# A change to a kernel

A Trainium2 kernel in raw Bass. Each change is traced through the code before it is run; then its result is given, and at the end why.

## The inputs

From the reference program:

~~~python
D_MODEL = 1024
BATCH = 1
SEQ = 512
DEPTH = 2
N_MIXERS = 2
HEAD_DIM = 64
A_Q_HEADS = 12
A_KV_HEADS = 4
A_GROUP = A_Q_HEADS // A_KV_HEADS
WINDOW = 128
BLOCK = 128
SPAN = BLOCK + 2 * WINDOW
B_HEADS = 12
GRID_W = 64
NB_ROWS_MAX = 8
NB_COLS = 16
MEM_HEADS = 4
MEM_LEN = 256
N_BUCKETS = 32
MAX_DISTANCE = 128
D_FF = -(-8 * D_MODEL // (3 * 256)) * 256
RMS_EPS = 1e-6
A_IN = (A_Q_HEADS + 2 * A_KV_HEADS + MEM_HEADS) * HEAD_DIM
B_IN = (3 * B_HEADS + MEM_HEADS) * HEAD_DIM
MIX_WIDTH = (A_Q_HEADS + MEM_HEADS) * HEAD_DIM
NEG = -1e30
DEPTH_2 = 1
DIL_GROUPS = ((128, 1), (512, 4), (2048, 16))
DIL_HEADS_PER_GROUP = 4
N_DIL_HEADS = DIL_HEADS_PER_GROUP * len(DIL_GROUPS)
N_SB_HEADS = 8
DIL_WIDTH = N_DIL_HEADS * HEAD_DIM
DIL_OUT_WIDTH = DIL_HEADS_PER_GROUP * HEAD_DIM
SB_WIDTH = N_SB_HEADS * HEAD_DIM
D_FF_2 = 4 * D_MODEL
NEG_INF = -1e30
IN_COLS = 3 * DIL_WIDTH + 3 * SB_WIDTH + 2 * D_MODEL
_drawn_inputs = setup_inputs
def setup_inputs(seed=0):
    out = dict(first_inputs(seed))
    for name, value in second_inputs(seed + 1).items():
        if name != "x":
            out[name + "_2"] = value
    return out
def setup_inputs(seed=0):
    import zlib
    import numpy as np
    out = dict(_drawn_inputs(seed))
    spreads = {}
    factors = {'sink_a': 8.0,
     'norm_mix_g_2': 8.0,
     'b_gate_2': 8.0,
     'norm_mlp_g_2': 5.097,
     'norm_final_g_2': 2.895}
    for name, (base, spread) in spreads.items():
        noise = np.random.default_rng([zlib.crc32(name.encode()), seed]).standard_normal(out[name].shape)
        drawn = base * np.exp(spread * noise) if base else spread * noise
        out[name] = __import__('jax').numpy.asarray(drawn.astype(out[name].dtype))
    for name, factor in factors.items():
        out[name] = (out[name] * factor).astype(out[name].dtype)
    return out
~~~

## The kernel

This version passes the check below. Parts that the changes do not touch are left out, as marked.

~~~python
import math
from contextlib import ExitStack
import numpy as np
import concourse.bass as bass
from concourse import mybir
P = 128
D = 1024
S = 512
DC = D // P
HD = 64
MEM = 256
FF = 2816
FC = FF // P
# ... lines 14 to 19 left out
G_MIX_PRE, G_MIX_POST, G_MEM, G_FFN_PRE, G_FFN_POST = (16 * n for n in range(5))
G_MIX2, G_MLP2, G_FINAL, G_BIAS = 80, 88, 96, 104
N_GAINS = 120
class Stage:
    def __init__(self, tiles, width=S, stair=False):
        self.tiles, self.width, self.stair = tiles, width, stair
    def after(self, k):
        return self.tiles[k][-1][0] + 1
def program(nc, t, out):
# ... lines 29 to 34 left out
    def tiles_of(w, n, first=0):
        return [[(unit(w[first + i], DC), 0, DC)] for i in range(n)]
    def value_units(w, groups):
        return [[unit(w[g][half], DC) for half in range(2)] for g in range(groups)]
# ... lines 39 to 42 left out
    proj, mem_k, mem_v, v_in, w_out, gate_up, down = [], [], [], [], [], [], []
    for layer in range(2):
        proj.append(Stage(tiles_of((t["w_qk_a"], t["w_qk_b"])[layer], (10, 14)[layer]), stair=True))
        if layer == 0:
            mem_k.append(Stage(tiles_of(t["w_mem_k"][0], 2), MEM))
            mem_v.append(value_units(t["w_mem_v"][0], 1))
        if layer == 0:
# ... lines 50 to 58 stand in the diff
    proj_dil = Stage(tiles_of(t["w_qk_dil"], 12), stair=True)
    v_dil = value_units(t["w_v_dil"], 1) + [wide_values(t["w_v_dil_wide"])]
    proj_sb = Stage(tiles_of(t["w_qk_sb"], 8))
    v_sb = value_units(t["w_v_sb"], 2)
    gates_sb = Stage([tiles_of(t["w_gates"], 1, 2 * q + 1)[0] for q in range(DC)])
# ... lines 64 to 70 left out
    N_UNITS = len(units)
    with ExitStack() as ctx:
        at = [(nc.sbuf_base + 31) // 32 * 32]
        def place(name, shape, dt=F32, offset=None):
            size = 4 * int(np.prod(shape[1:]))
            if offset is None:
                offset = at[0]
                at[0] += (size + 31) // 32 * 32
            return nc.alloc_sbuf_tensor_at(name, shape, dt, offset=offset)
        xT = place("xT", [P, DC, S])
        h_hi = place("h_hi", [P, DC, S], F32R)
        x_moved = place("x_moved", [P, DC, S], F32, at[0] - 4 * DC * S)
        h_lo_at = at[0]
        h_lo = place("h_lo", [P, DC, S], F32R)
        f_in_h = place("f_in_h", [P, DC, S], F32, h_lo_at)
# ... lines 86 to 90 left out
        K = 1024
        a_hi = place("a_hi", [P, FC, S], F32R)
        a_lo = place("a_lo", [P, FC, S], F32R)
        low, high = big, big + 44 * K
# ... lines 95 to 108 left out
        L_lo = place("L_lo", [P, 1280], F32R, low + 21 * K)
        ident_r = place("ident_r", [P, P], F32R, low + 26 * K)
        sb_key = place("sb_key", [P, S], F32, low + 29 * K)
        memT = place("memT", [P, DC, MEM], F32, high + 20 * K)
        hc_hi = place("hc_hi", [P, DC, S], F32R, high + 12 * K)
# ... lines 114 to 119 stand in the diff
        sq_x = place("sq_x", [P, DC, S], F32, low + 8 * K)
        sq_mem = place("sq_mem", [P, DC, MEM], F32, low + 28 * K)
        bias_at = at[0]
# ... lines 123 to 132 stand in the diff
        pts_dil = [pt_dil[:, i, :] for i in range(4)]
        bias_dil = [bias_dil0, bias_dil1]
        pts_short = [pt_short[:, i, :] for i in range(4)]
        sq_sum = place("sq_sum", [P, S])
        sum_lo = place("sum_lo", [P, S], F32R, at[0] - 4 * S)
        sum_hi = place("sum_hi", [P, S], F32R, bias_at + 8 * K)
        rstd = place("rstd", [P, S])
        rstd_mem = place("rstd_mem", [P, MEM])
# ... lines 141 to 147 stand in the diff
        neg_tri = place("neg_tri", [P, P], F32R)
        neg_ones = place("neg_ones", [P, P], F32R)
        unseen = place("unseen", [P, P], F32R)
        zero_bias = place("zero_bias", [P, MEM])
# ... lines 152 to 163 left out
        ps = [ctx.enter_context(nc.psum_tensor(f"bank{i}", [P, 512], F32)) for i in range(8)]
        def sem(name):
            return ctx.enter_context(nc.semaphore(name))
        w_loaded = [sem(f"w_loaded{i}") for i in range(4)]
        w_rest_loaded, w_rest_hi, w_rest_split = sem("w_rest_loaded"), sem("w_rest_hi"), sem("w_rest_split")
        w_hi_done, w_split, unit_done = sem("w_hi_done"), sem("w_split"), sem("unit_done")
        acc_read_act, merged = sem("acc_read_act"), sem("merged")
# ... lines 171 to 175 left out
        ln_done, rstd_done, col_ready, col_read = sem("ln_done"), sem("rstd_done"), sem("col_ready"), sem("col_read")
        h_hi_done, h_ready = sem("h_hi_done"), sem("h_ready")
# ... lines 178 to 180 left out
        acc_read_dve = sem("acc_read_dve")
        act_done, prod_done, a_hi_done, a_ready = sem("act_done"), sem("prod_done"), sem("a_hi_done"), sem("a_ready")
        table_mm, table_set, table_out = sem("table_mm"), sem("table_set"), sem("table_out")
        bias_in = [sem(f"bias_in{i}") for i in range(4)]
        bias_set, masks_in, x_turned = sem("bias_set"), sem("masks_in"), sem("x_turned")
        s_ready, s_masked, p_exp = sem("s_ready"), sem("s_masked"), sem("p_exp")
        den_done, rden_done, p_ready = sem("den_done"), sem("rden_done"), sem("p_ready")
        t_ready, pt_copied, pv_done = sem("t_ready"), sem("pt_copied"), sem("pv_done")
        o_hi_done, o_ready = sem("o_hi_done"), sem("o_ready")
        z_ready, z_abs, e_done, l_done = sem("z_ready"), sem("z_abs"), sem("e_done"), sem("l_done")
# ... lines 191 to 196 stand in the diff
        def reordered(layer, dst, src):
            if layer == 0:
                return dst.rearrange("p (q r) -> p r q", q=GRID), src.rearrange("p (r q) -> p r q", q=GRID)
            return dst.rearrange("p (r q) -> p q r", q=GRID), src.rearrange("p (q r) -> p q r", q=GRID)
# ... lines 201 to 217 left out
        def bank_of(st, side, k):
            new, old = 4 * (side % 2), 4 * ((side + 1) % 2)
# ... lines 220 to 322 left out
        STICK = {0: (0, 0, 0), 1: (1, 0, 512), 3: (1, 384, 896), 2: (2, 0, 1024)}
# ... lines 324 to 326 left out
        def _(sp):
            def load(u):
                src, chunks = units[u]
                if u >= 4:
                    sp.wait_ge(unit_done, u - 3)
                sp.dma_start(slot(w_raw, u), src.rearrange("p c j -> p (c j)")).then_inc(w_loaded[u % 4], 16)
            def load_x(part):
                cs = slice(2 * part, 2 * part + 2)
# ... lines 335 to 346 left out
            sp.dma_start(memT[:, :, :], t["memT"]).then_inc(mem_in, 16)
            sp.dma_start(one_hot[:, :], t["one_hot"]).then_inc(table_in, 16)
            sp.dma_start(table[:, :], t["t5_table"]).then_inc(table_in, 16)
            sp.dma_start(window[:, :], t["window"]).then_inc(table_in, 16)
            sp.dma_start(ident[:, :], t["ident"]).then_inc(consts_in, 16)
# ... lines 352 to 358 stand in the diff
                sp.dma_start(out[:, c, :], y_buf[:, c, :]).then_inc(y_out, 16)
            sp.wait_ge(y_out, 16 * DC)
        @block.gpsimd
        def _(pool):
# ... lines 363 to 376 left out
            def sum_kept(n, kept, width):
                pool.wait_ge(sq_summed, n)
                for c in range(1, DC):
                    pool.wait_ge(sq_done, DC * n + c + 1)
                    first = kept[:, 0, :] if c == 1 else sq_sum[:, :width]
# ... lines 382 to 401 left out
            def biases(phase):
# ... lines 403 to 409 left out
                for pair in range(len(through)):
# ... lines 411 to 426 left out
                    if phase == 1:
                        for half in range(2):
# ... lines 429 to 431 left out
                            for dst, src in ((slice(256, 448), slice(64, 256)), (slice(448, 640), slice(0, 192)),
# ... lines 433 to 435 left out
                                nc.gpsimd.tensor_tensor(bias_grid[:, slot, dst], table_of[:, src],
                                                        grid_masks[:, dst], ALU.add).then_inc(bias_set, 1)
            for layer in range(2):
                if layer:
                    pool.dma_start(grid_masks[:, :], t["grid_masks"]).then_inc(masks_in, 16)
# ... lines 441 to 450 stand in the diff
            split_sum(10, S)
            sum_streamed(11)
        @block.scalar
        def _(act):
# ... lines 455 to 463 left out
            def dense(st, read=lambda k, acc, done: None, early=0):
                for k in range(len(st.tiles)):
                    for u, _, _ in st.tiles[k]:
                        hi_to(u + 3)
                    if k == len(st.tiles) - 1:
                        hi_to(st.after(k) + 1 + early)
                    read(k, bank_of(st, side[0], k), st.after(k))
                side[0] += 1
            def values(groups, read):
                for g, us in enumerate(groups):
                    for u in us:
                        hi_to(u + 3)
                    act.wait_ge(unit_done, us[-1] + 1)
                    read(g, [ps[4 * (side[0] % 2) + kt] for kt in range(4)], width=128 * len(us))
                    side[0] += 1
            def values_by_tile(us, tiles, g, read):
                def ready(kt):
                    if kt < tiles - 1:
                        parts[0] += 1
                        act.wait_ge(v_part, parts[0])
                    else:
                        act.wait_ge(unit_done, us[-1] + 1)
# ... lines 486 to 496 left out
            def statistic(n, dst, acc, width=S):
                act.wait_ge(sq_summed, n + 1)
                if n_dve[0]:
                    act.wait_ge(acc_read_dve, n_dve[0])
                if n_x[0]:
                    act.wait_ge(x_ready, n_x[0])
                nc.scalar.activation(dst[:, :width], acc[:, :width], ACT.Ln, bias=eps[:, 0:1],
                                     scale=(-1.0 if n in kept_stats else 1.0) / D).then_inc(ln_done, 1)
                act.wait_ge(ln_done, n + 1)
                nc.scalar.activation(dst[:, :width], dst[:, :width], ACT.Exp, scale=-0.5).then_inc(rstd_done, 1)
            def turn_x(layer, c):
                dst, src = reordered(layer, x_moved[:, c, :], xT[:, c, :])
                nc.scalar.copy(dst, src).then_inc(x_turned, 1)
            def read_f(n, f, at_, gain, turned_layer=None):
                def read(k, acc, done):
                    act.wait_ge(unit_done, done)
                    square_streamed(n, k, acc[:, :])
                    if k < 4:
                        nc.scalar.activation(f[:, at_ + k, :], acc[:, :], ACT.Copy,
                                             scale=gains[:, gain + k:gain + k + 1]).then_inc(acc_read_act, 1)
# ... lines 517 to 523 stand in the diff
                    lead(c, xT[:, c, :], h_hi[:, c, :], gain)
                    if c < 2:
                        act.wait_ge(sq_summed, n)
# ... lines 527 to 532 stand in the diff
                    if k == k_at:
                        cols[0] += 1
                        act.wait_ge(col_ready, cols[0])
                        nc.scalar.activation(dst[:, :n], ps[4 * ((side[0] + 1) % 2)][:, :n], ACT.Copy).then_inc(col_read, 1)
                return read
# ... lines 538 to 576 left out
            def softmax(phase, o_hi, beside=None, last_values=None, read=None):
                steps = attention[phase]
                n = len(steps)
                if last_values:
                    hi_to(last_values[1] + 1)
                for s in range(n + S_LAG_V):
                    if s == 2 and last_values:
                        values_by_tile(last_values, *read)
                    if phase < 2:
                        if 0 <= s - S_LAG_T < n:
                            copy_turned(phase, s - S_LAG_T, steps)
                        if s < n:
                            exps(phase, s, steps[s])
                        if 0 <= s - S_LAG_V < n:
                            copy_output(phase, s - S_LAG_V, steps, o_hi)
                        if last_values and s >= n:
                            hi_to(last_values[1] + 2 + s - n)
                    else:
                        if s < n:
                            exps(phase, s, steps[s])
                        if s < len(beside.tiles) + 1:
                            hi_to(beside.tiles[0][0][0] + s + 3)
                        if 0 <= s - S_LAG_V < n:
                            copy_output(phase, s - S_LAG_V, steps, o_hi)
                        if 0 <= s - S_LAG_T < n:
                            copy_turned(phase, s - S_LAG_T, steps)
                pv[0] += n
# ... lines 604 to 627 left out
            statistic(0, rstd, ps[4])
            act.wait_ge(consts_in, 64)
            act.wait_ge(mem_in, 16)
# ... lines 631 to 649 stand in the diff
                    for half in range(2):
                        tile, to = (kt + half, 1 - half) if 0 < kt + half < 4 else (0, half)
                        nc.scalar.activation(v_buf[rows(to), tile, 256 * g:256 * g + width], accs[kt][rows(half), :width],
                                             ACT.Copy, scale=col[rows(half), kt:kt + 1]).then_inc(acc_read_act, 1)
            def read_gate(k, acc, done):
                p, pair = k // 2 % 2, k // 2
                if k % 2 == 0:
                    act.wait_ge(acc_read_dve, n_dve[0] + k + 1)
# ... lines 658 to 661 left out
            for layer in range(2):
                if layer == 0:
                    turned_read = columns(9, col, 4)
                    def read_first(k, acc, done):
# ... lines 666 to 669 left out
                        turned_read(k, acc, done)
                        if k == 9:
                            cols[0] += 1
                            nc.scalar.activation(col_mem[:, :], ps[4][:, 8:10], ACT.Copy).then_inc(col_read, 1)
# ... lines 674 to 680 stand in the diff
                else:
# ... lines 682 to 691 stand in the diff
                for inner in range(2):
                    n = 2 + 4 * layer + 2 * inner
                    act.wait_ge(sq_summed, n)
# ... lines 695 to 703 stand in the diff
                    statistic(n + 1, rstd, ps[4 * ((side[0] + 1) % 2)])
                    if inner:
# ... lines 706 to 814 left out
        def _(dve):
            ahead, side = [0], [0]
            n_h, n_prod, n_a, n_dve, n_silu, n_td, n_x = [0], [0], [0], [0], [0], [0], [0]
            def lo_to(u):
                while ahead[0] <= min(u, N_UNITS - 1):
                    v = ahead[0]
                    dve.wait_ge(w_hi_done, v + 1)
# ... lines 822 to 832 stand in the diff
            def values(groups):
                for us in groups:
                    for u in us:
                        lo_to(u + 3)
                side[0] += len(groups)
            def trail(c, src, dst_hi, dst_lo, gain):
                dve.wait_ge(h_hi_done, n_h[0] + c + 1)
                nc.vector.scalar_tensor_tensor(dst_lo, src, gains[:, gain + c:gain + c + 1], dst_hi.bitcast(F32),
                                               ALU.mult, ALU.subtract).then_inc(h_ready, 1)
            def add_normed(n, f, at_, f_side, post, pre, turned_layer=None):
# ... lines 843 to 846 left out
                def scale(c):
# ... lines 848 to 861 left out
                dve.wait_ge(rstd_done, n + 1)
                for c in range(2):
# ... lines 864 to 869 stand in the diff
                        add(c + 2)
                n_td[0] += DC
                n_h[0] += DC
            def read_qk(q_tiles, dst):
                def read(k, acc, done):
                    dve.wait_ge(unit_done, done)
                    scale = HD ** -0.5 if k in q_tiles else 1.0
                    nc.vector.scalar_tensor_tensor(dst(k), acc[:, :], scale, rstd[:, :], ALU.mult,
                                                   ALU.mult).then_inc(acc_read_dve, 1)
                return read
            def softmax(phase, o_hi, o_lo, beside=None, read=None, last_values=None):
# ... lines 881 to 884 left out
                def output_remainder(d):
# ... lines 886 to 890 left out
                    dst, src = o_lo[:, st.pair, :], bank_in(phase, 6 + st.pair_no % 2)[:, :]
                    lead = o_hi[:, st.pair, :].bitcast(F32)
                    if phase == 2:
                        lead = unclassed(lead, src)[0]
                        dst, src = unclassed(dst, src)
# ... lines 896 to 979 left out
            def read_proj_a(k, acc, done):
                if k == 0:
                    dve.wait_ge(rstd_done, 1)
                if 6 <= k < 8:
                    dve.wait_ge(unit_done, done)
                    for kv in range(2):
                        for half in range(2):
                            nc.vector.tensor_tensor(k_buf[rows(half), 2 * (k - 6) + kv, :], acc[rows(kv), :],
                                                    rstd[rows(kv), :], ALU.mult).then_inc(acc_read_dve, 1)
                else:
                    read_qk(range(10), lambda k: q_buf[:, k if k < 6 else k - 2, :])(k, acc, done)
            def read_proj_b(k, acc, done):
                if k == 0:
# ... lines 993 to 1005 stand in the diff
                dst, of = reordered(layer, (act_out, raw)[k % 2][:, p, :], acc[:, :])
                nc.vector.tensor_tensor(dst, of, reordered(layer, raw[:, p, :], rstd[:, :])[1],
                                        ALU.mult).then_inc(acc_read_dve, 1)
                if k % 2:
                    dve.wait_ge(acc_read_dve, n_dve[0] + k + 1)
                    dve.wait_ge(act_done, n_silu[0] + pair + 1)
                    nc.vector.tensor_tensor(raw[:, p, :], raw[:, p, :], act_out[:, p, :], ALU.mult).then_inc(prod_done, 1)
                    dve.wait_ge(a_hi_done, n_a[0] + pair + 1)
                    nc.vector.tensor_tensor(a_lo[:, pair, :], raw[:, p, :], a_hi[:, pair, :].bitcast(F32),
                                            ALU.subtract).then_inc(a_ready, 1)
            for layer in range(2):
# ... lines 1017 to 1039 stand in the diff
                n_dve[0] += 2 * FC
# ... lines 1041 to 1048 stand in the diff
            def read_dilated(k, acc, done):
                dve.wait_ge(unit_done, done)
                dst, src, root = q_buf[:, k, :] if k < 6 else k2_buf[:, k - 6, :], acc[:, :], rstd[:, :]
                scale = HD ** -0.5 if k < 6 else 1.0
                def write(of, part, roots):
                    nc.vector.scalar_tensor_tensor(of, part, scale, roots, ALU.mult, ALU.mult).then_inc(acc_read_dve, 1)
# ... lines 1055 to 1167 left out
        def _(pe):
# ... lines 1169 to 1185 left out
            def end_side(act=0, dve=0, x=0, lent=0):
                borrowed[0] = n_dve[0] + lent if lent else 0
                n_act[0] += act
                n_dve[0] += dve
                n_x[0] += x
                freed.append((n_act[0], n_dve[0], n_x[0]))
                side[0] += 1
            def chunk_order(st):
                if not st.stair:
                    plain = [(k, i, c) for k, tile in enumerate(st.tiles) for i, (_, _, m) in enumerate(tile)
                             for c in range(m)]
                    if st is w_out2:
# ... lines 1198 to 1204 stand in the diff
                    if c == 0:
                        pe.wait_ge(w_hi_done, u + 1)
                    mm(acc, w_hi[:, u % 4, cols], rhs(c)[0], start=c == 0, stop=False)
                    if c == 0:
                        pe.wait_ge(w_split, u + 1)
                    mm(acc, w_lo[:, u % 4, cols], rhs(c)[0], start=False, stop=False)
                def remainder(k, c):
                    u = st.tiles[k][0][0]
                    acc, cols = bank_of(st, side[0], k)[:, :], slice(P * c, P * c + P)
                    last = mm(acc, w_hi[:, u % 4, cols], rhs(c)[1], start=False, stop=c == DC - 1)
# ... lines 1215 to 1246 left out
                for c in range(3 if opening else 0, DC):
# ... lines 1248 to 1254 left out
                    if c >= 2:
                        whole(2, c - 2)
# ... lines 1257 to 1262 stand in the diff
                wait_reads(freed[-2])
# ... lines 1264 to 1274 stand in the diff
                    u, first, m = st.tiles[k][i]
                    if i == 0 and c == 0 and bank_before(st, k) >= 0:
                        s, n = reads(bank_before(st, k))
                        pe.wait_ge(s, n)
                    if c == 0:
                        pe.wait_ge(w_split, u + 1)
                    chunk = first + c
                    if k == 0:
                        wait_rhs(chunk)
                    hi, lo = rhs(chunk) if st is not gates or k % 3 == 0 else (o2_hi[:, chunk, :], o2_lo[:, chunk, :])
                    acc = bank_of(st, side[0], k)[:, :st.width]
                    cols = slice(P * c, P * c + P)
                    w1, w2 = w_hi[:, u % 4, cols], w_lo[:, u % 4, cols]
                    start, end = i == 0 and c == 0, i == len(st.tiles[k]) - 1 and c == m - 1
                    mm(acc, w1, hi, start=start, stop=False)
                    mm(acc, w1, lo, start=False, stop=False)
                    last = mm(acc, w2, hi, start=False, stop=end)
# ... lines 1292 to 1310 left out
            def reads_of(sem_, base, counts=None):
                return lambda k: (sem_, base + (k + 1 if counts is None else sum(counts[:k + 1])))
# ... lines 1313 to 1361 left out
            def values(groups, hi, lo, tiles, reads=1):
                for us in groups:
                    begin_side()
                    for half in range(2):
                        values_half(us, half, hi, lo, tiles)
                    end_side(act=reads * tiles)
            def add_seven(n, acc):
                def add():
                    if n_norm[0]:
                        pe.wait_ge(ln_done, n_norm[0])
                    pe.wait_ge(sq_pooled, stat_count(n + 1))
                    mm(acc[:, :], ones[:, :], sq_sum[:, :], start=True, stop=False)
                return add
            def add_last(n, acc):
                pe.wait_ge(sq_done, DC * (n + 1))
                mm(acc[:, :], ones[:, :], sq[:, 1, :], start=False, stop=True).then_inc(sq_summed, 1)
                n_norm[0] += 1
            def add_all(n, acc, width=S):
                def add():
                    if n_norm[0]:
                        pe.wait_ge(ln_done, n_norm[0])
                    pe.wait_ge(masks_rounded, 3)
                    pe.wait_ge(sum_split, kept_stats.index(n) + 1)
                    mm(acc[:, :width], neg_ones[:, :], sum_hi[:, :width], start=True, stop=False)
                    mm(acc[:, :width], neg_ones[:, :], sum_lo[:, :width], start=False, stop=True).then_inc(sq_summed, 1)
                    n_norm[0] += 1
                return add
# ... lines 1389 to 1531 left out
            def mh(c):
# ... lines 1533 to 1536 left out
            for layer in range(2):
                n = 5 * layer
                old = 4 * ((side[0] + 1) % 2)
                if layer == 0:
                    n_h[0] += DC
                counts = [1] * 6 + [4] * 2 + [1] * 2 if layer == 0 else [1] * 14
                def turn_both():
                    pe.wait_ge(rstd_done, 2)
                    pe.wait_ge(consts_in, 64)
                    turn_rms(0, rstd, 4, ps[old])()
                    turn_rms(1, rstd_mem, 2, ps[old], 8)()
                if layer == 0:
# ... lines 1549 to 1555 stand in the diff
                    dense(mem_k[0], mh, None, wait_h)
# ... lines 1557 to 1567 stand in the diff
                for inner in range(2):
                    n = 2 + 4 * layer + 2 * inner
                    new, old = 4 * (side[0] % 2), 4 * ((side[0] + 1) % 2)
                    if inner == 0:
# ... lines 1572 to 1574 left out
                        dense(w_out[layer], h, reads_of(acc_read_act, n_act[0]), wait_o,
                              {}, [(k, c) for k in range(2) for c in range(7)] + [(2, 0), (2, 1)])
                    else:
                        dense(down[layer], a, reads_of(acc_read_act, n_act[0]), wait_a(FC))
# ... lines 1579 to 1593 stand in the diff
            counts = [4] * 2 + [1] * 10
            dense(proj_dil, h, reads_of(acc_read_dve, n_dve[0], counts), wait_h,
                  {(5, 2): add_all(9, ps[old]), (6, 3): turn_rms(9, rstd, 4, ps[old], 0, True)})
            end_side(dve=18, lent=13)
# ... lines 1598 to 1710 left out
    for q0, k0, keys in ((16, 8, 32), (0, 0, 24), (48, 40, 24)):
# ... lines 1712 to 1719 left out
        at = 0
# ... lines 1721 to 1753 left out
    w2 = x["w_in_2"][0]
# ... lines 1755 to 1777 left out
        "w_mem_k": np.stack([_tiles(mem[i][:, :256]) for i in range(2)]),
# ... lines 1779 to 1784 left out
        "w_out": np.stack([_tiles(x["w_out"][i]) for i in range(2)]),
# ... lines 1786 to 1799 left out
def kernel(**inputs):
    import concourse.bacc as bacc
    from concourse.bass_utils import run_bass_kernel_spmd
    arrays = {**_lay_out({k: np.asarray(v) for k, v in inputs.items()}), **_constants()}
    nc = bacc.Bacc("TRN2", target_bir_lowering=False, num_devices=1)
# ... lines 1805 to 1810 stand in the diff
    y = np.asarray(r.results[0]["out_0"])
    return np.ascontiguousarray(y.transpose(2, 1, 0)).reshape(1, S, D)
~~~

## The check

Each version is built for the chip and then run in the instruction-level simulator with its race detector on. The run must end, and the outputs must be finite and agree with the reference within bounds. A version can fail by a data race, a semaphore race, a deadlock, NaN or inf, wrong values, a read of memory that it has not written, or a refusal by the build. The simulator fills memory that was never written with NaN and refuses most reads of bytes that still belong to an earlier tile.

## Change 1, to the kernel above

~~~diff
--- before.py
+++ after.py
@@ -50,9 +50,6 @@
             v_in.append(value_units(t["w_v_a"], 1))
         else:
             v_in.append([wide_values(t["w_v_b_wide"])] + value_units(t["w_v_b"], 1))
-        if layer == 0:
-            mem_k.append(Stage(tiles_of(t["w_mem_k"][1], 2), MEM))
-            mem_v.append(value_units(t["w_mem_v"][1], 1))
         w_out.append(Stage(tiles_of(t["w_out"][layer], DC)))
         gate_up.append(Stage(tiles_of(t["w_gu"][layer], 2 * FC), stair=True))
         down.append(Stage(split_tiles(t["w_down"][layer], DC, ((0, 8), (8, 7), (15, 7)))))
@@ -114,6 +111,12 @@
         hc_lo = place("hc_lo", [P, DC, S], F32R, high + 28 * K)
         mh_hi = a_hi[:, 18:22, :].rearrange("p a (b t) -> p (a b) t", b=2)
         mh_lo = a_lo[:, 18:22, :].rearrange("p a (b t) -> p (a b) t", b=2)
+        mem_k_raw = [place("mem_k_raw0", [P, DC * P], F32, high + 32 * K), place("mem_k_raw1", [P, DC * P], F32, low + 24 * K)]
+        mem_k_lo = [place("mem_k_lo0", [P, DC * P], F32R, high + 32 * K), place("mem_k_lo1", [P, DC * P], F32R, low + 24 * K)]
+        mem_k_hi = place("mem_k_hi", [P, 2, DC * P], F32R, high + 24 * K)
+        mem_v_raw = place("mem_v_raw", [P, 2, DC * P], F32, h_lo_at + 8 * K)
+        mem_v_lo = place("mem_v_lo", [P, 2, DC * P], F32R, h_lo_at + 8 * K)
+        kept_hi = place("kept_hi", [P, DC, MEM], F32R, low)
         o2_hi, o2_lo = a_hi[:, 16:22, :], a_lo[:, 16:22, :]
         f_in_big = place("f_in_big", [P, DC, S], F32, low)
         y_buf = place("y_buf", [P, DC, S], F32, low)
@@ -123,10 +126,12 @@
         bias_dil0 = place("bias_dil0", [P, 1536])
         at[0] += 4 * 2 * 1280 - 4 * 1536
         bias_window = place("bias_window", [P, 4, 386], F32, bias_at)
+        mem_v_hi = place("mem_v_hi", [P, 2, DC * P], F32R, bias_at)
         sb_ks = place("sb_ks", [P, 2, S], F32R, bias_at)
         sb_qs = place("sb_qs", [P, 2, S], F32R, bias_at + 4 * K)
         sq = place("sq", [P, 2, S])
         sb_ql = place("sb_ql", [P, 2, S], F32R, at[0])
+        kept_lo_a = place("kept_lo_a", [P, 4, MEM], F32R, at[0])
         raw = place("raw", [P, 2, S])
         act_out = place("act_out", [P, 2, S])
         probs_short = [prob_short[:, i, :] for i in range(6)]
@@ -141,7 +146,9 @@
         col = place("col", [P, 8])
         col_mem = place("col_mem", [P, 2])
         sb_qk = place("sb_qk", [P, 4, S], F32, at[0])
+        kept_lo_b = place("kept_lo_b", [P, 2, MEM], F32R, at[0])
         mk = place("mk", [P, 2, 2, MEM])
+        kept_lo_c = place("kept_lo_c", [P, 2, MEM], F32R, at[0])
         mv = place("mv", [P, 2, 2, 256])
         ident = place("ident", [P, P])
         ones = place("ones", [P, P])
@@ -191,6 +198,9 @@
         l_hi_done, l_ready, masks_rounded = sem("l_hi_done"), sem("l_ready"), sem("masks_rounded")
         l_set, c_ready, a_exp = sem("l_set"), sem("c_ready"), sem("a_exp")
         sb_hi, sb_lo, v_ready = sem("sb_hi"), sem("sb_lo"), sem("v_ready")
+        mem_w_in, mem_w_hi, mem_w_split = sem("mem_w_in"), sem("mem_w_hi"), sem("mem_w_split")
+        mem_kept, kept_hi_in, kept_lo_in = sem("mem_kept"), sem("kept_hi_in"), sem("kept_lo_in")
+        mem_product, mem_k_read, mem_v_read = sem("mem_product"), sem("mem_k_read"), sem("mem_v_read")
         y_ready, y_out = sem("y_ready"), sem("y_out")
         def slot(tensor, u):
             return tensor[:, u % 4, :units[u][1] * P]
@@ -352,7 +362,22 @@
             sp.dma_start(raw[:, 0, :P], t["neg_tri"]).then_inc(consts_in, 16)
             sp.dma_start(raw[:, 0, P:2 * P], t["unseen"]).then_inc(consts_in, 16)
             sp.dma_start(sinks[:, :], t["sinks"]).then_inc(consts_in, 16)
-            for u in range(4, N_UNITS):
+            for u in range(4, w_out[0].tiles[0][0][0]):
+                load(u)
+            for i in range(2):
+                sp.dma_start(mem_k_raw[i][:, :], t["w_mem_k"][1][i].rearrange("p c j -> p (c j)")).then_inc(mem_w_in, 16)
+            sp.wait_ge(h_ready, 3 * DC)
+            sp.dma_start(t["mem_scratch"][0], mh_hi.bitcast(F32)).then_inc(mem_kept, 16)
+            sp.dma_start(t["mem_scratch"][1], mh_lo.bitcast(F32)).then_inc(mem_kept, 16)
+            for u in range(w_out[0].tiles[0][0][0], down[0].tiles[1][1][0]):
+                load(u)
+            sp.wait_ge(a_ready, FC)
+            for half in range(2):
+                sp.dma_start(mem_v_raw[:, half, :], t["w_mem_v"][1][0, half].rearrange("p c j -> p (c j)")).then_inc(mem_w_in, 16)
+            sp.wait_ge(mem_kept, 32)
+            for dst, cs in ((kept_lo_a, slice(0, 4)), (kept_lo_b, slice(4, 6)), (kept_lo_c, slice(6, 8))):
+                sp.dma_start(dst[:, :, :].bitcast(F32), t["mem_scratch"][1][:, cs, :]).then_inc(kept_lo_in, 16)
+            for u in range(down[0].tiles[1][1][0], N_UNITS):
                 load(u)
             for c in range(DC):
                 sp.wait_ge(y_ready, c + 1)
@@ -441,10 +466,14 @@
                     pool.wait_ge(masks_in, 16)
                 biases(layer)
                 sum_streamed(2 + 4 * layer)
-                pool.wait_ge(h_ready, DC * (4, 6)[layer] - 1)
+                pool.wait_ge(w_split, gate_up[layer].tiles[3][0][0] + 1)
                 sum_kept(3 + 4 * layer, sq_x, S)
                 sum_streamed(4 + 4 * layer)
-                pool.wait_ge(h_ready, DC * (5, 7)[layer] - 1)
+                if layer == 0:
+                    pool.wait_ge(mem_kept, 32)
+                    pool.wait_ge(unit_done, down[0].tiles[DC - 1][0][0] + 1)
+                    pool.dma_start(kept_hi[:, :, :].bitcast(F32), t["mem_scratch"][0]).then_inc(kept_hi_in, 16)
+                pool.wait_ge(w_split, (proj[1], proj_dil)[layer].tiles[3][0][0] + 1)
                 sum_kept(5 + 4 * layer, sq_x, S)
             biases(2)
             sum_streamed(10)
@@ -517,7 +546,25 @@
                     if turned_layer is not None and k < 4:
                         turn_x(turned_layer, 2 * k)
                         turn_x(turned_layer, 2 * k + 1)
+                    if n == 2 and k == 3:
+                        round_mem_keys()
+                    if n == 4 and k == 4:
+                        round_mem_values()
                 return read
+            def round_mem_keys():
+                act.wait_ge(h_ready, 3 * DC)
+                act.wait_ge(mem_w_in, 32)
+                for i in range(2):
+                    nc.scalar.copy(mem_k_hi[:, i, :], mem_k_raw[i][:, :]).then_inc(mem_w_hi, 1)
+            def round_mem_values():
+                act.wait_ge(mem_w_in, 64)
+                for half in range(2):
+                    nc.scalar.copy(mem_v_hi[:, half, :], mem_v_raw[:, half, :]).then_inc(mem_w_hi, 1)
+            def read_mem_values(acc):
+                act.wait_ge(mem_product, 2)
+                for kt in range(2):
+                    nc.scalar.activation(mv[:, 1, kt, :], acc[:, 256 * kt:256 * kt + 256], ACT.Copy,
+                                         scale=col_mem[:, kt:kt + 1]).then_inc(mem_v_read, 1)
             def leads(n, gain, split):
                 for c in range(DC):
                     act.wait_ge(x_ready, n_x[0] - DC + c + 1)
@@ -527,6 +574,8 @@
                     nc.scalar.activation(sq_x[:, c, :], xT[:, c, :], ACT.Square).then_inc(sq_done, 1)
                     if c == 4:
                         hi_to(split)
+                if n == 5:
+                    read_mem_values(ps[4 * (side[0] % 2) + 3])
                 hi_to(split + 4)
             def columns(k_at, dst, n):
                 def read(k, acc, done):
@@ -631,19 +680,17 @@
             for c in range(DC):
                 lead(c, memT[:, c, :], mh_hi[:, c, :], G_MEM)
                 nc.scalar.activation(sq_mem[:, c, :], memT[:, c, :], ACT.Square).then_inc(sq_done, 1)
-            def mem_values(layer):
-                def read(g, accs, ready=lambda kt: None, width=256):
-                    for kt in range(2):
-                        ready(kt)
-                        nc.scalar.activation(mv[:, layer, kt, :], accs[kt][:, :256], ACT.Copy,
-                                             scale=col_mem[:, kt:kt + 1]).then_inc(acc_read_act, 1)
-                return read
-            def read_values(g, accs, at_=0, width=256):
+            def mem_values(g, accs, width):
+                for kt in range(2):
+                    nc.scalar.activation(mv[:, 0, kt, :], accs[kt][:, :256], ACT.Copy,
+                                         scale=col_mem[:, kt:kt + 1]).then_inc(acc_read_act, 1)
+            def read_values(g, accs, ready=lambda kt: None, at_=0, width=256):
                 for kt in range(4):
+                    ready(kt)
                     nc.scalar.activation(v_buf[:, kt, 256 * g:256 * g + width], accs[kt][:, :width], ACT.Copy,
                                          scale=col[:, at_ + kt:at_ + kt + 1]).then_inc(acc_read_act, 1)
             def read_dilated_values(g, accs, width):
-                read_values(g, accs, 4 if g else 0, width)
+                read_values(g, accs, at_=4 if g else 0, width=width)
             def read_shifted_values(g, accs, ready=lambda kt: None, width=256):
                 for kt in range(4):
                     ready(kt)
@@ -674,7 +721,7 @@
                     dense(proj[0], read_first)
                     n_dve[0] += 6 + 8 + 2
                     dense(mem_k[0])
-                    values(mem_v[0], mem_values(0))
+                    values(mem_v[0], mem_values)
                     n_dve[0] += 2
                     for c in range(DC):
                         lead(c, memT[:, c, :], mh_hi[:, c, :], G_MEM + 8)
@@ -682,10 +729,7 @@
                     dense(proj[1], columns(6, col, 4))
                     n_dve[0] += 14
                 if layer == 0:
-                    values(v_in[0], read_values)
-                    dense(mem_k[1])
-                    n_dve[0] += 2
-                    softmax(0, h_hi, None, mem_v[1][0], (2, 0, mem_values(1)))
+                    softmax(0, h_hi, None, v_in[0][0], (4, 0, read_values))
                 else:
                     values(v_in[1][:1], read_shifted_values)
                     softmax(1, h_hi, None, v_in[1][1], (4, 2, read_shifted_values))
@@ -695,9 +739,9 @@
                     if inner:
                         logs_and_exps()
                     st = (w_out, down)[inner][layer]
-                    dense(st, read_f(n, (f_in_big, f_in_h)[inner], 4 * inner,
+                    dense(st, read_f(n, (f_in_big, f_in_h)[inner], 0,
                                      (G_MIX_POST, G_FFN_POST)[inner] + 8 * layer, (None, layer)[inner]), early=1)
-                    statistic(n, rstd, ps[4 * (side[0] % 2) + 3])
+                    statistic(n, rstd, ps[4 * (side[0] % 2) + (2, 3)[layer]])
                     n_x[0] += DC
                     gain = (G_FFN_PRE + 8 * layer, (G_MIX_PRE + 8, G_MIX2)[layer])[inner]
                     leads(n + 1, gain, st.after(DC - 1) + 3)
@@ -822,11 +866,11 @@
                     nc.vector.tensor_tensor(slot(w_lo, v), slot(w_raw, v), slot(w_hi, v).bitcast(F32),
                                             ALU.subtract).then_inc(w_split, 1)
                     ahead[0] += 1
-            def dense(st, read=lambda k, acc, done: None, early=0, last=None):
+            def dense(st, read=lambda k, acc, done: None, early=0):
                 for k in range(len(st.tiles)):
                     for u, _, _ in st.tiles[k]:
-                        lo_to(u + 3 if last is None else min(u + 3, last))
-                    if k == len(st.tiles) - 1 and last is None:
+                        lo_to(u + 3)
+                    if k == len(st.tiles) - 1:
                         lo_to(st.after(k) + 1 + early)
                     read(k, bank_of(st, side[0], k), st.after(k))
                 side[0] += 1
@@ -864,6 +908,8 @@
                     scale(c)
                     add(c)
                 for c in range(DC):
+                    if n == 4 and c == 4:
+                        dve.wait_ge(mem_product, 2)
                     trail(c, xT[:, c, :], h_hi[:, c, :], h_lo[:, c, :], pre)
                     if c + 2 < DC:
                         scale(c + 2)
@@ -993,13 +1039,27 @@
                     dve.wait_ge(rstd_done, 6)
                 read_qk((0, 1, 2, 3, 4, 5, 12, 13),
                         lambda k: k_buf[:, k - 6, :] if 6 <= k < 12 else q_buf[:, k if k < 6 else k - 6, :])(k, acc, done)
-            def read_mem_k(layer):
-                def read(k, acc, done):
-                    dve.wait_ge(unit_done, done)
-                    dve.wait_ge(rstd_done, 2)
-                    nc.vector.tensor_tensor(mk[:, layer, k, :], acc[:, :MEM], rstd_mem[:, :],
-                                            ALU.mult).then_inc(acc_read_dve, 1)
-                return read
+            def read_mem_k(k, acc, done):
+                dve.wait_ge(unit_done, done)
+                dve.wait_ge(rstd_done, 2)
+                nc.vector.tensor_tensor(mk[:, 0, k, :], acc[:, :MEM], rstd_mem[:, :], ALU.mult).then_inc(acc_read_dve, 1)
+            def split_mem_keys(k, acc, done):
+                for i in range(2 if k == 4 else 0):
+                    dve.wait_ge(mem_w_hi, i + 1)
+                    nc.vector.tensor_tensor(mem_k_lo[i][:, :], mem_k_raw[i][:, :], mem_k_hi[:, i, :].bitcast(F32),
+                                            ALU.subtract).then_inc(mem_w_split, 1)
+            def split_mem_values(k, acc, done):
+                for half in range(2 if k == 5 else 0):
+                    dve.wait_ge(mem_w_hi, 2 + half + 1)
+                    nc.vector.tensor_tensor(mem_v_lo[:, half, :], mem_v_raw[:, half, :], mem_v_hi[:, half, :].bitcast(F32),
+                                            ALU.subtract).then_inc(mem_w_split, 1)
+            def read_mem_keys(acc):
+                dve.wait_ge(mem_product, 1)
+                for i in range(2):
+                    nc.vector.tensor_tensor(mk[:, 1, i, :], acc[:, MEM * i:MEM * i + MEM], rstd_mem[:, :],
+                                            ALU.mult).then_inc(mem_k_read, 1)
+            def nothing(k, acc, done):
+                pass
             def read_gate_up(k, acc, done):
                 p, pair = k // 2 % 2, k // 2
                 dve.wait_ge(unit_done, done)
@@ -1017,23 +1077,23 @@
                 dense(proj[layer], (read_proj_a, read_proj_b)[layer])
                 n_dve[0] += (6 + 8 + 2, 14)[layer]
                 if layer == 0:
-                    dense(mem_k[0], read_mem_k(0))
+                    dense(mem_k[0], read_mem_k)
                     values(mem_v[0])
                     dve.wait_ge(unit_done, mem_v[0][0][-1] + 1)
                     for c in range(DC):
                         trail(c, memT[:, c, :], mh_hi[:, c, :], mh_lo[:, c, :], G_MEM + 8)
                     n_h[0] += DC
                 if layer == 0:
-                    values(v_in[0])
-                    dense(mem_k[1], read_mem_k(1), 0, mem_v[1][0][1])
-                    n_dve[0] += 4
+                    n_dve[0] += 2
                 else:
                     values(v_in[1][:1])
                 dve.wait_ge(table_out, 16)
-                softmax(layer, h_hi, h_lo, None, None, (mem_v[1][0], v_in[1][1])[layer])
+                softmax(layer, h_hi, h_lo, None, None, (v_in[0][0], v_in[1][1])[layer])
                 n = 2 + 4 * layer
-                dense(w_out[layer], early=1)
+                dense(w_out[layer], (split_mem_keys, nothing)[layer], early=1)
                 add_normed(n, f_in_big, 0, side[0] - 1, G_MIX_POST + 8 * layer, G_FFN_PRE + 8 * layer)
+                if layer == 0:
+                    read_mem_keys(ps[4 * (side[0] % 2) + 3])
                 lo_to(w_out[layer].after(DC - 1) + 7)
                 dve.wait_ge(rstd_done, n + 2)
                 dense(gate_up[layer], read_gate_up)
@@ -1041,8 +1101,8 @@
                 n_a[0] += FC
                 n_prod[0] += FC
                 n_silu[0] += FC
-                dense(down[layer], early=1)
-                add_normed(n + 2, f_in_h, 4, side[0] - 1, G_FFN_POST + 8 * layer, (G_MIX_PRE + 8, G_MIX2)[layer],
+                dense(down[layer], (split_mem_values, nothing)[layer], early=1)
+                add_normed(n + 2, f_in_h, 0, side[0] - 1, G_FFN_POST + 8 * layer, (G_MIX_PRE + 8, G_MIX2)[layer],
                            layer)
                 lo_to(down[layer].after(DC - 1) + 7)
             dve.wait_ge(rstd_done, 10)
@@ -1198,7 +1258,7 @@
                         plain = plain[:7] + plain[8:15] + [plain[7]] + plain[15:]
                     return plain
                 return [(k, 0, c) for k in range(3, len(st.tiles)) for c in range(DC)]
-            def stairs(st, rhs, wait_rhs):
+            def stairs(st, rhs, wait_rhs, beside=None):
                 def lead_part(k, c):
                     u = st.tiles[k][0][0]
                     acc, cols = bank_of(st, side[0], k)[:, :], slice(P * c, P * c + P)
@@ -1257,6 +1317,8 @@
                     wait_rhs(c)
                     remainder(0, c)
                     remainder(1, c)
+                    if beside and c < 2:
+                        beside(c)
                 whole(2, DC - 2)
                 whole(2, DC - 1)
             def keep_busy(times, u):
@@ -1264,11 +1326,39 @@
                 pe.wait_ge(w_split, u + 1)
                 for _ in range(times):
                     mm(ps[4 * (side[0] % 2) + 2][:, :], neg_ones[:, :], w_hi[:, u % 4, :S], start=True, stop=True)
-            def dense(st, rhs, reads, wait_rhs=lambda chunk: None, hooks={}, begun=()):
+            def mem_keys(i, chunks):
+                acc = ps[4 * (side[0] % 2) + 3][:, MEM * i:MEM * i + MEM]
+                for c in chunks:
+                    w1, w2 = mem_k_hi[:, i, P * c:P * c + P], mem_k_lo[i][:, P * c:P * c + P]
+                    mm(acc, w1, mh_hi[:, c, :], start=i == 0 and c == 0, stop=False, skip_group_check=True)
+                    mm(acc, w1, mh_lo[:, c, :], start=False, stop=False, skip_group_check=True)
+                    last = mm(acc, w2, mh_hi[:, c, :], start=False, stop=i == 1 and c == DC - 1, skip_group_check=True)
+                if i == 1 and c == DC - 1:
+                    last.then_inc(mem_product, 1)
+            def mem_values(half, chunks):
+                for c in chunks:
+                    w1, w2 = mem_v_hi[:, half, 256 * c:256 * c + 256], mem_v_lo[:, half, 256 * c:256 * c + 256]
+                    at_ = 4 * half + c
+                    lo = kept_lo_a[:, at_, :] if at_ < 4 else kept_lo_b[:, at_ - 4, :] if at_ < 6 else kept_lo_c[:, at_ - 6, :]
+                    for kt in range(2):
+                        acc, keys = ps[4 * (side[0] % 2) + 3][:, 256 * kt:256 * kt + 256], slice(P * kt, P * kt + P)
+                        first, end = at_ == 0 and kt == 0, at_ == DC - 1 and kt == 1
+                        mm(acc, kept_hi[:, at_, keys], w1, start=first, stop=False, skip_group_check=True)
+                        mm(acc, kept_hi[:, at_, keys], w2, start=False, stop=False, skip_group_check=True)
+                        last = mm(acc, lo[:, keys], w1, start=False, stop=end, skip_group_check=True)
+                if half == 1 and c == 3:
+                    last.then_inc(mem_product, 1)
+            def rest_of_mem_keys(c):
+                mem_keys(1, range(4 + 2 * c, 6 + 2 * c))
+            def rest_of_mem_values(c):
+                mem_values(1, range(2 + c, 3 + c))
+            def dense(st, rhs, reads, wait_rhs=lambda chunk: None, hooks={}, begun=(), beside=None, fourth=None):
                 begin_side()
                 seen = 0
                 if st.stair:
-                    stairs(st, rhs, wait_rhs)
+                    stairs(st, rhs, wait_rhs, beside)
+                if fourth:
+                    pe.wait_ge(fourth, 2)
                 for k, i, c in chunk_order(st):
                     if (k, c) in begun:
                         continue
@@ -1549,7 +1639,8 @@
                     hooks = {(3, 0): turn_table, (5, 2): add_first, (8, 3): add_all(1, ps[old], MEM), (9, 3): turn_both}
                 else:
                     hooks = {(5, 2): add_all(n, ps[old]), (6, 3): turn_rms(n, rstd, 4, ps[old])}
-                dense(proj[layer], h, reads_of(acc_read_dve, n_dve[0], counts), wait_h, hooks)
+                dense(proj[layer], h, reads_of(acc_read_dve, n_dve[0], counts), wait_h, hooks, (),
+                      (None, rest_of_mem_values)[layer], (None, mem_v_read)[layer])
                 end_side(dve=sum(counts), lent=sum(counts[:7]))
                 if layer == 0:
                     n_h[0] += DC
@@ -1557,11 +1648,8 @@
                     end_side(dve=2)
                     values(mem_v[0], mh_hi, mh_lo, 2)
                 if layer == 0:
-                    values(v_in[0], h_hi, h_lo, 4)
                     n_h[0] += DC
-                    dense(mem_k[1], mh, None, wait_h)
-                    end_side(dve=2)
-                    softmax(0, None, None, None, (mem_v[1][0], mh_hi, mh_lo, 2, 1), w_out[0])
+                    softmax(0, None, None, None, (v_in[0][0], h_hi, h_lo, 4, 1), w_out[0])
                 else:
                     values_wide(v_in[1][0], h_hi, h_lo, 2)
                     softmax(1, None, None, None, (v_in[1][1], h_hi, h_lo, 4, 2), w_out[1])
@@ -1579,15 +1667,29 @@
                     end_side(act=4)
                     after = (gate_up[layer], (proj[1], proj_dil)[layer])[inner].tiles[0][0][0]
                     wait_reads(freed[-2])
-                    add_seven(n, ps[old + 3])()
-                    add_last(n, ps[old + 3])
-                    keep_busy(14, after)
+                    statistic = ps[old + (2, 3)[layer]]
+                    add_seven(n, statistic)()
+                    add_last(n, statistic)
+                    if layer:
+                        keep_busy(14, after)
+                    elif inner == 0:
+                        pe.wait_ge(h_ready, 3 * DC)
+                        pe.wait_ge(mem_w_split, 2)
+                        mem_keys(0, range(DC))
+                        mem_keys(1, range(4))
+                    else:
+                        pe.wait_ge(kept_lo_in, 48)
+                        pe.wait_ge(kept_hi_in, 16)
+                        pe.wait_ge(mem_w_split, 4)
+                        mem_values(0, range(4))
+                        mem_values(1, range(2))
                     n_x[0] += DC
                     n_h[0] += DC
                     freed[-1] = (n_act[0], n_dve[0], n_x[0])
                     if inner:
                         continue
-                    dense(gate_up[layer], h, reads_of(acc_read_dve, n_dve[0]), wait_h, {(5, 2): add_all(n + 1, ps[new])})
+                    dense(gate_up[layer], h, reads_of(acc_read_dve, n_dve[0]), wait_h, {(5, 2): add_all(n + 1, ps[new])},
+                          (), (rest_of_mem_keys, None)[layer], (mem_k_read, None)[layer])
                     n_a[0] += FC
                     end_side(dve=2 * FC, lent=7)
             old = 4 * ((side[0] + 1) % 2)
@@ -1805,6 +1907,7 @@
     f32 = mybir.dt.float32
     t = {n: nc.dram_tensor(f"in_{n}", list(a.shape), f32, kind="ExternalInput").ap() for n, a in arrays.items()}
     t["table_scratch"] = nc.dram_tensor("table_scratch", [12, 23, 512], f32, kind="Internal").ap()
+    t["mem_scratch"] = nc.dram_tensor("mem_scratch", [2, P, DC, MEM], f32, kind="Internal").ap()
     out = nc.dram_tensor("out_0", [P, DC, S], f32, kind="ExternalOutput").ap()
     program(nc, t, out)
     r = run_bass_kernel_spmd(nc, [{f"in_{n}": a for n, a in arrays.items()}], core_ids=[0])
~~~

### Trace

1. Hunks, in order.
- Units: `mem_k[1]` and `mem_v[1]` leave the unit list, four units fewer.
- Places: `mem_k_raw/lo/hi` in the big region, `mem_v_raw/lo` on h_lo chunks 4-7, `kept_hi` at low, `mem_v_hi` at `bias_at`, `kept_lo_a/b/c` on raw, mk and mv.
- Nine semaphores: `mem_w_in`, `mem_w_hi`, `mem_w_split`, `mem_kept`, `kept_hi_in`, `kept_lo_in`, `mem_product`, `mem_k_read`, `mem_v_read`.
- SP: the unit loads are cut in three, with waits and extra DMAs between.
- Pool: `sum_kept` waits become `w_split`; a kept_hi DMA is added.
- ACT: roundings in `read_f`, `read_mem_values`, the layer-0 values moved into softmax, f index 4 to 0, statistic bank 3 to 2 in layer 0.
- DVE: splits at w_out k=4 and down k=5, `read_mem_keys`, a wait at trail 4, values and mem_k[1] removed.
- PE: `mem_keys`, `mem_values`, `beside`, `fourth`.
- DRAM: `mem_scratch` [2, P, DC, MEM].

2. Places in the big region. low = big, high = big + 44 K. a_hi is 22 × 2 KiB = 44 KiB, so mh_hi is low+36..44 K and mh_lo is high+36..44 K. mem_k_raw0 is high+32..36 K, mem_k_hi is high+24..32 K, mem_k_raw1 is low+24..28 K. They miss mh, f_in_big (low+0..16 K), sq_x (low+8..24 K) and sq_mem (low+28..36 K). mem_k_hi overlaps memT's upper half (high+24..28 K), but `round_mem_keys` waits `h_ready, 3 * DC`, after the last trail of memT. Which attention buffers lie under raw0 and raw1 is in lines left out.

3. mem keys in PSUM. Does `i == 1` lose its sums to the start flag? Only i=0, c=0 has start; columns 256..511 then overwrite and afterwards accumulate, as the Trainium skill's PSUM page states. Statistic is in bank +2 and the keys in bank +3 of the same side, both after `wait_reads(freed[-2])`. Tile 2 of gate_up first writes bank +2 after `wait_rhs(1)`, which follows rstd and hence the Ln read. Tile 3 waits `mem_k_read` 2. Closed by `pe.wait_ge(fourth, 2)`.

4. f_in_h at index 0. trail(c) now writes h_lo[c], where f chunk c lay. add(c) precedes x_ready, then ACT's lead, then `dve.wait_ge(h_hi_done, n_h[0] + c + 1)`, then trail(c). Ordered. For mem_v_lo under chunks 4-7, `if n == 4 and c == 4` waits for `mem_product` 2, and PE reaches that at stair c=1, needing only chunks 0 and 1. No cycle there.

5. mem_v_hi at `bias_at` against the later biases placed there, `bias_dil0`. Pool reaches `biases(1)`, and behind it `biases(2)`, after waiting `w_split` for proj[1] tile 3, unit p+3. DVE in down splits no further than p+2, so p+3 is split after add_normed, which waited `mem_product` 2. Closed by that wait.

6. kept_lo. SP loads it after `a_ready, FC`, when raw's last reader has finished; kept_lo_b covers mk[:, 0] and kept_lo_c covers mv[:, 0], both for the finished layer-0 attention. kept_hi waits for the first unit of down's last tile, so a_hi chunks 0-3 have been read. Whether a builder check minds an F32R operand filled through a bitcast DMA is not shown; the Trainium skill does not say.

7. SP waits, with unit numbers. Counting in call order: proj[0] has 10 units, 0..9; mem_k[0] has 10, 11; mem_v[0] is one group of two, 12, 13; v_in[0] is `value_units(t["w_v_a"], 1)`, 14, 15; `w_out.append` follows, so `w_out[0].tiles[0][0][0]` = 16. Before the change 16 would have been the first unit of mem_k[1], and loads ran on without a pause. A nonzero starting number would shift all of these alike.
SP now runs `for u in range(4, w_out[0].tiles[0][0][0])`, so the last load is unit 15, waiting `unit_done` 12. Then two mem_k DMAs, then `sp.wait_ge(h_ready, 3 * DC)`, that is 24. Unit 16 is loaded only after that wait.

8. What is h_ready 24? Batches of 8: h, mh of layer 0, mh of layer 1. The old pool wait `DC * (4, 6)[layer] - 1` puts the batch of statistic 3 fourth, so the third is the second mh batch, the trails with `G_MEM + 8`. PE's `n_h` steps agree.

9. Can those trails run before unit 16 is loaded? DVE, layer 0, in order: `dense(mem_k[0], read_mem_k)`: u=10 gives lo_to(13), u=11 gives lo_to(14), then lo_to(after(1) + 1) = lo_to(13). All loaded. Next `values(mem_v[0])`, whose body is `for u in us: lo_to(u + 3)`: u=12 gives lo_to(15), u=13 gives lo_to(16).
lo_to(16) goes round its loop to v=16 and executes `dve.wait_ge(w_hi_done, 17)`. The cap `min(u, N_UNITS - 1)` is far above 16. Only after this come `dve.wait_ge(unit_done, mem_v[0][0][-1] + 1)` and the `G_MEM + 8` trails.

10. Can w_hi_done reach 17 without load(16)? It counts rounded units, and unit 16's rounding reads w_raw slot 0, refilled by load(16), which increments w_loaded[0]. ACT's own `values` also calls `hi_to(u + 3)` = hi_to(16) before its second mh leads; the body of hi_to is left out, but DVE's wait alone is enough. Every printed load of unit 16 lies in SP's second range, past the h_ready wait. No other queue loads units in the printed lines.

11. The cycle: SP waits for h_ready 24 before load(16); DVE waits for w_hi_done 17 before the trails that raise h_ready from 16 to 24; w_hi_done 17 needs load(16). The maximum h_ready before the stall is 16. No engine timing changes this. PE could finish mem_v units 12 and 13 and still free nothing, since SP is held by h_ready and not by unit_done.

12. The later SP cut, checked likewise: loads stop before down's tile 1, second unit, d+4, so d..d+3 are in. gate_up's last lo_to is d+2, so `a_ready, FC` can be met there. That cut is sound; the first one is one unit short.

13. Weighing: the cycle of steps 7 to 11 is met on every schedule, early in layer 0 before any of the new products. The F32R question of step 6 and the unseen aliases of step 2 are only possible. The forecast is that the run stops with SP, ACT and DVE waiting on one another.

Verdict before the run: it deadlocks (chance of passing: 4 in 100).

### Result

The version deadlocked.

~~~text
DeadlockException: Deadlock detected!
simulate(): machine quiescent with 18 timeline(s) still parked — deadlock:
  core 0 I-1333: parked on SemWait { wait: SyncWait { sync_type: semaphore, id: 100, ant_name: Some("w_loaded0"), wait_mode: sem_ge_imm, wait_value: Some(80), wait_reg: None }, receive_overhead_ns: 8 }
  core 0 I-177: parked on SemWait { wait: SyncWait { sync_type: semaphore, id: 132, ant_name: Some("h_ready"), wait_mode: sem_ge_imm, wait_value: Some(24), wait_reg: None }, receive_overhead_ns: 0 }
  core 0 I-3555: parked on SemWait { wait: SyncWait { sync_type: semaphore, id: 107, ant_name: Some("w_hi_done"), wait_mode: sem_ge_imm, wait_value: Some(17), wait_reg: None }, receive_overhead_ns: 7 }
[cut]
~~~

## Trying a fix

Steps 7 to 11 found this cycle. `w_loaded0` 80 is slot 0's fifth load, unit 16; `h_ready` 24 is SP's wait; `w_hi_done` 17 is DVE's. Fifteen further timelines are cut. Unit 16 must be loaded before SP waits, with the second range starting one later.

~~~diff
--- before.py
+++ after.py
@@ -363,5 +363,5 @@
             sp.dma_start(raw[:, 0, P:2 * P], t["unseen"]).then_inc(consts_in, 16)
             sp.dma_start(sinks[:, :], t["sinks"]).then_inc(consts_in, 16)
-            for u in range(4, w_out[0].tiles[0][0][0]):
+            for u in range(4, w_out[0].tiles[0][0][0] + 1):
                 load(u)
             for i in range(2):
@@ -370,5 +370,5 @@
             sp.dma_start(t["mem_scratch"][0], mh_hi.bitcast(F32)).then_inc(mem_kept, 16)
             sp.dma_start(t["mem_scratch"][1], mh_lo.bitcast(F32)).then_inc(mem_kept, 16)
-            for u in range(w_out[0].tiles[0][0][0], down[0].tiles[1][1][0]):
+            for u in range(w_out[0].tiles[0][0][0] + 1, down[0].tiles[1][1][0]):
                 load(u)
             sp.wait_ge(a_ready, FC)
~~~

Load 16 waits only for `unit_done` 13, which unit 12 supplies from the first memory batch. ACT and DVE then pass unit 16 and reach the `G_MEM + 8` work, so `h_ready` reaches 24; nothing printed needs unit 17 earlier. Each unit is still loaded once. The key DMAs start no earlier than before. The risk lies in faults hidden so far: unseen aliases of the new places, or the F32R tiles filled by DMA. Chance of passing: 77 in 100.

The patched version passed the check.

The pass confirms the cycle and shows that one more unit before SP's wait is enough. The patch cures the fault and keeps the new products. It gives up one small thing: the two key DMAs now follow load 16 and its wait for `unit_done` 13, where they followed load 15 and 12. The two range edits ran together, and the patched version was not run on a chip.

## Why change 1 failed

The rule comes from the code: a queue must not wait for a result that needs its own later load. Before the change SP ran `for u in range(4, N_UNITS)` and held only on `unit_done`, which no later load was needed to raise, so the look-ahead of DVE could always be fed. A chip would hang too (not run), since the Trainium skill's hang page lists unsatisfiable semaphore waits as a cause.

The trace in hindsight. The forecast was right. Steps 9 to 11 decided it, and they hold: `lo_to(16)` comes before the `G_MEM + 8` trails, with every printed load of unit 16 behind SP's wait. The message also settles step 7's remark about "a nonzero starting number": the fifth load of slot 0 is unit 16.

Step 12's "one unit short" is borne out by the patched version, which adds exactly one unit. Its "That cut is sound" stands in the simulator, as the patched version keeps the down cut, though it rested on `split_tiles`, which is left out. Steps 3 and 4 leaned on partly omitted `stairs` lines, and step 10 on the omitted body of `hi_to`.

The F32R doubt of step 6 and the alias doubt of step 2 concern lines that the patched version retains, so the check accepted them.

To carry over. When a wait is inserted into a queue of prefetch loads, find the highest unit that the consumers' look-ahead (here `lo_to(u + 3)`) demands before they produce the awaited value. The cut must lie after that unit.
